# A change to a kernel

A Trainium2 kernel in Tile. Each change is traced through the code before it is run; then its result is given, and at the end why.

## The inputs

From the reference program:

~~~python
D_MODEL = 1024
BATCH = 1
SEQ = 256
DEPTH = 2
D_MIX = D_MODEL
D_LRU = 3 * D_MODEL // 8
D_RET = 3 * D_MODEL // 8
D_SSM = D_MIX - D_LRU - D_RET
LRU_HEADS = 6
LRU_BLOCK = D_LRU // LRU_HEADS
CONV_WIDTH = 4
LRU_C = 8.0
RET_HEADS = 6
RET_HEAD_DIM = D_RET // RET_HEADS
RET_CHUNK = 128
ROPE_BASE = 10000.0
SSM_GROUP = 16
SSM_GROUPS = D_SSM // SSM_GROUP
SSM_STATE = 64
D_FF = ((8 * D_MODEL // 3 + 255) // 256) * 256
N_IN = 2 * D_LRU + 4 * D_RET + D_SSM
SPLITS = (D_LRU, 2 * D_LRU, 2 * D_LRU + D_RET, 2 * D_LRU + 2 * D_RET,
          2 * D_LRU + 3 * D_RET, 2 * D_LRU + 4 * D_RET)
N_MOD = 9
DEEPNORM_ALPHA = (2.0 * DEPTH) ** 0.25
DEEPNORM_BETA = (8.0 * DEPTH) ** -0.25
MACARON_HALF = 0.5
LN_EPS = 1e-5
kernel_name = "hymba_style_lru_retention_s5_macaron_deepnorm"
F32 = jnp.float32
~~~

The reference program's inputs, by name, type and shape:

~~~text
x: float32 [1, 256, 1024]
c: float32 [1, 1024]
positions: int32 [1, 256]
ada_w: float32 [2, 1024, 9216]
ada_b: float32 [2, 9216]
ln_g: float32 [2, 3, 1024]
ln_b: float32 [2, 3, 1024]
ffn1_w1: float32 [2, 1024, 2816]
ffn1_w3: float32 [2, 1024, 2816]
ffn1_w2: float32 [2, 2816, 1024]
mix_w_in: float32 [2, 1024, 2560]
conv_w: float32 [2, 4, 384]
conv_b: float32 [2, 384]
lru_wa: float32 [2, 6, 64, 64]
lru_ba: float32 [2, 384]
lru_wx: float32 [2, 6, 64, 64]
lru_bx: float32 [2, 384]
lru_lam: float32 [2, 384]
ret_gn_g: float32 [2, 384]
ret_gn_b: float32 [2, 384]
ssm_lam_re: float32 [2, 16, 64]
ssm_lam_im: float32 [2, 16, 64]
ssm_log_step: float32 [2, 16]
ssm_b_re: float32 [2, 16, 64, 16]
ssm_b_im: float32 [2, 16, 64, 16]
ssm_c_re: float32 [2, 16, 16, 64]
ssm_c_im: float32 [2, 16, 16, 64]
ssm_d: float32 [2, 256]
ssm_w_glu: float32 [2, 256, 256]
ssm_b_glu: float32 [2, 256]
mix_w_out: float32 [2, 1024, 1024]
ffn2_w1: float32 [2, 1024, 2816]
ffn2_w3: float32 [2, 1024, 2816]
ffn2_w2: float32 [2, 2816, 1024]
~~~

## The kernel

This version passes the check below. Parts that the changes do not touch are left out, as marked.

~~~python
import math
from contextlib import ExitStack
import concourse.bass as bass
import concourse.tile as tile
from concourse import mybir
from concourse._compat import with_exitstack
F32 = mybir.dt.float32
F32R = mybir.dt.float32r
I32 = mybir.dt.int32
AF = mybir.ActivationFunctionType
ALU = mybir.AluOpType
PSUM = bass.MemoryType.PSUM
L, D, T, FF = 2, 1024, 256, 2816
KD = D // 128
H, DH, CH = 6, 64, 128
ALPHA = (2.0 * L) ** 0.25
EPS = 1e-5
MAGIC = 1.5 * 2.0 ** 23
TWO_PI = 2.0 * math.pi
PI_IN = 3.1415925
C_ID, C_MASK, C_QD, C_KD, C_INV, C_END = 0, 128, 896, 1280, 1286, 1318
R_LNG, R_LNB, R_CW, R_CB, R_BA, R_BX, R_LAM = 0, 24, 48, 60, 63, 66, 69
R_SD, R_BG, R_LR, R_LI, R_LS, R_C = 72, 74, 76, 84, 96, 104
def _cw_parts():
    import numpy as np
    parts, rest = [], TWO_PI
    for _ in range(3):
        m, e = math.frexp(rest)
        p = math.floor(m * 2 ** 11) / 2 ** 11 * 2.0 ** e
        parts.append(p)
        rest -= p
    parts.append(float(np.float32(rest)))
    return parts
CW = _cw_parts()
def _consts():
    import numpy as np
    c = np.zeros((128, C_END), np.float32)
    c[:, C_ID:C_ID + 128] = np.eye(128, dtype=np.float32)
    lg = np.log1p(-np.exp2(-5.0 - np.arange(H)))
    i = np.arange(CH, dtype=np.float64)
    diff = i[None, :] - i[:, None]
    m = np.where(diff[:, None, :] >= 0, np.exp(lg[None, :, None] * np.maximum(diff, 0)[:, None, :]), 0.0)
    c[:, C_MASK:C_QD] = (m[:, [0, 2, 4, 1, 3, 5]] * DH ** -0.5).reshape(128, H * CH)
    qd = np.exp(lg[:, None] * (i + 1.0)[None, :])
    for h in range(H):
        c[(h % 2) * 64:(h % 2) * 64 + 64, C_QD + (h // 2) * 128:C_QD + (h // 2) * 128 + 128] = qd[h]
    c[:, C_KD:C_INV] = (np.exp(lg[None, :] * (CH - 1 - i)[:, None]) * DH ** -0.5)
    half = DH // 2
    c[:, C_INV:C_END] = (10000.0 ** (-(np.arange(half, dtype=np.float32) / np.float32(half)).astype(np.float64)))[None, :]
    return c
FFN_SLOTS = 21
HB = 4
RB = 3
@with_exitstack
def trunk_kernel(ctx: ExitStack, tc: tile.TileContext, a: dict, cst: bass.AP, out: bass.AP):
    nc = tc.nc
    V, S, G, PE, SP = nc.vector, nc.scalar, nc.gpsimd, nc.tensor, nc.sync
    cp = ctx.enter_context(tc.tile_pool(name="cp", bufs=1))
    wp = ctx.enter_context(tc.tile_pool(name="wp", bufs=HB))
    s4 = ctx.enter_context(tc.tile_pool(name="s4", bufs=13))
    s2 = ctx.enter_context(tc.tile_pool(name="s2", bufs=12))
    sm = ctx.enter_context(tc.tile_pool(name="sm", bufs=8))
    pr = ctx.enter_context(tc.tile_pool(name="pr", bufs=4, space=PSUM))
    py = ctx.enter_context(tc.tile_pool(name="py", bufs=2, space=PSUM))
    dp = ctx.enter_context(tc.tile_pool(name="dp", bufs=1, space=bass.MemoryType.DRAM))
    def t4(shape, name, dt=F32):
        return s4.tile(shape, dt, tag="s4", name=name)
    def t2(shape, name, dt=F32):
        return s2.tile(shape, dt, tag="s2", name=name)
    def small(shape, name):
        return sm.tile(shape, F32, tag="sm", name=name)
    def tiny(shape, name):
        return sm.tile(shape, F32, tag="ti", name=name, bufs=10)
    def bank(name):
        return pr.tile([128, 512], F32, tag="r", name=name)
    def acc2(name):
        return py.tile([128, 1024], F32, tag="y", name=name)
    cs = cp.tile([128, C_END], F32, name="cs")
    ident = cs[:, C_ID:C_ID + 128]
    cond = cp.tile([128, KD], F32, name="cond")
    hpi = cp.tile([128, 1], F32, name="hpi")
    mhalf = cp.tile([128, 6], F32, name="mhalf")
    PT = cp.tile([128, L, 128], F32, name="PT")
    abT = cp.tile([128, L, 72], F32, name="abT")
    x_res = cp.tile([128, 2, D], F32, name="x_res")
    xTh = cp.tile([128, 2, KD, 128], F32R, name="xTh")
    xTl = cp.tile([128, 2, KD, 128], F32R, name="xTl")
    modFM = cp.tile([128, L, 12, KD], F32, name="modFM")
    SB = cp.tile([128, L, 3, 2, KD], F32, name="SB")
    rc = cp.tile([128, 2, 32], F32, name="rc")
    rs = cp.tile([128, 2, 2, 32], F32, name="rs")
    sp8 = cp.tile([128, 2, L, 3], F32, name="sp8")
    ssmq = cp.tile([128, L, 8, 3], F32, name="ssmq")
    cs8 = cp.tile([128, 2, L, 8, 8], F32, name="cs8")
    gates = cp.tile([128, 2, 3, 128], F32, name="gates")
    glu = cp.tile([128, 2, 256], F32, name="glu")
    gn = cp.tile([128, 2, 384], F32, name="gn")
    BT = cp.tile([128, 2, 2, 128], F32, name="BT")
    CT = cp.tile([128, 3, 8, 2, 16], F32, name="CT")
    gtd = {}
    def fm(l, row, n):
        return PT[:, l, row:row + n]
    def reduce_turns(x, k, u):
        V.tensor_scalar(k, x, 1.0 / (TWO_PI * u), MAGIC, op0=ALU.mult, op1=ALU.add)
        V.tensor_scalar(k, k, MAGIC, None, op0=ALU.subtract)
        for p in CW:
            V.scalar_tensor_tensor(out=x, in0=k, scalar=-p * u, in1=x, op0=ALU.mult, op1=ALU.add)
    def clamp_pi(x):
        V.tensor_scalar(x, x, PI_IN, -PI_IN, op0=ALU.min, op1=ALU.max)
    def cosine(dst, tmp, x):
        S.activation(tmp, x, AF.Abs)
        S.activation(dst, tmp, AF.Sin, bias=hpi, scale=-1.0)
    class Piece:
        def __init__(self, shape, src, nm, lo_eng):
            self.raw = wp.tile([128, 2048], F32, tag="raw", name=nm, bufs=RB)
            self.shape, self.nm, self.lo_eng = shape, nm, lo_eng
            n = shape[0] * shape[1]
            SP.dma_start(self.raw[:, :n].rearrange("p (k f) -> p k f", k=shape[0]), src)
        def convert(self):
            n = self.shape[0] * self.shape[1]
            hi = wp.tile([128, 2048], F32R, tag="wh", name=self.nm + "h")
            lo = wp.tile([128, 2048], F32R, tag="wl", name=self.nm + "l")
            S.copy(hi[:, :n], self.raw[:, :n])
            self.lo_eng.tensor_tensor(lo[:, :n], self.raw[:, :n], hi[:, :n].bitcast(F32), op=ALU.subtract)
            self.hi = hi[:, :n].rearrange("p (k f) -> p k f", k=self.shape[0])
            self.lo = lo[:, :n].rearrange("p (k f) -> p k f", k=self.shape[0])
    descs = []
    def add_desc(shape, src, nm, eng=None):
        descs.append((shape, src, nm, eng or V))
    def rows_k(w, r0, r1, c0, c1):
        return w[r0:r1, c0:c1].rearrange("(k p) f -> p k f", p=128)
    def ffn_descs(l, s):
        w1, w3, w2 = [a[f"ffn{1 if s == 0 else 2}_{n}"][l] for n in ("w1", "w3", "w2")]
        for c in range(5):
            for w, nm in ((w1, "w1"), (w3, "w3")):
                if l == s == 0 and (c == 0 or (c == 1 and nm == "w1")):
                    continue
                for h in range(2):
                    add_desc([4, 512], rows_k(w, h * 512, h * 512 + 512, 512 * c, 512 * c + 512), f"{nm}{l}{s}{c}{h}",
                             G if c == 0 and nm == "w3" else None)
            if c:
                for i in range(2):
                    r0 = 512 * (c - 1) + 256 * i
                    add_desc([2, 1024], rows_k(w2, r0, r0 + 256, 0, D), f"w2{l}{s}{c - 1}{i}")
        for w, nm in ((w1, "w1"), (w3, "w3")):
            add_desc([8, 256], rows_k(w, 0, D, 2560, FF), f"{nm}{l}{s}5")
        for i in range(3):
            r0 = 2048 + 256 * i
            add_desc([2, 1024], rows_k(w2, r0, r0 + 256, 0, D), f"w2{l}{s}4{i}")
    OUT_ORDER = [(0, 1), (6, 7), (2, 3), (4, 5)]
    def mixer_descs(l):
        win, wout = a["mix_w_in"][l], a["mix_w_out"][l]
        def cols(c0, nm, eng=None):
            add_desc([8, 256], rows_k(win, 0, D, c0, c0 + 256), f"{nm}{l}", eng)
        for i in range(3):
            cols(768 + 256 * i, f"wq{i}", G if i == 2 else None)
        cols(2304, "wus")
        for i in range(3):
            cols(256 * i, f"wl{i}")
        for i in range(3):
            cols(1536 + 256 * i, f"wv{i}", G)
        for k0, k1 in OUT_ORDER:
            add_desc([2, 1024], rows_k(wout, k0 * 128, k1 * 128 + 128, 0, D), f"wo{l}{k0}")
    for l in range(L):
        ffn_descs(l, 0)
        mixer_descs(l)
        ffn_descs(l, 2)
    st = {"next": 0, "live": 0}
    ready = []
    def load_next():
        ready.append(Piece(*descs[st["next"]]))
        st["next"] += 1
        st["live"] += 1
        return ready[-1]
    def pump():
        while st["live"] < HB and st["next"] < len(descs):
            load_next().convert()
    def take():
        if not ready:
            pump()
        return ready.pop(0)
    def release(n=1):
        st["live"] -= n
    evq, postq, finq, bgq, adaq, lateq = [], [], [], [], [], []
    rate = [0.0, 0.0]
    def run(q):
        items, q[:] = list(q), []
        for f in items:
            f()
    def set_bg(items, slots, wait=0):
        bgq.extend(items)
        rate[0] = len(bgq) / slots
        rate[1] = -wait * rate[0]
    def slot():
        run(evq)
        pump()
        rate[1] += rate[0]
        run(lateq)
        run(adaq)
        while rate[1] >= 1.0 and bgq:
            bgq.pop(0)()
            rate[1] -= 1.0
    def flush_bg():
        while bgq:
            bgq.pop(0)()
            run(adaq)
        run(adaq)
        run(lateq)
    def mm3(o, lh, ll, rh, rl, start, stop):
        PE.matmul(o, lh, rh, start=start, stop=False)
        PE.matmul(o, lh, rl, start=False, stop=False)
        PE.matmul(o, ll, rh, start=False, stop=stop)
    def add_cond(acc, raw, kk, first, on_v):
        ck = cond[:, kk:kk + 1]
        if first:
            S.activation(acc, raw, AF.Identity, scale=ck)
        elif on_v:
            V.scalar_tensor_tensor(out=acc, in0=raw, scalar=ck, in1=acc, op0=ALU.mult, op1=ALU.add)
        else:
            S.activation(raw, raw, AF.Identity, scale=ck)
            G.tensor_tensor(acc, acc, raw, op=ALU.add)
    def ada_vec(l, j, ring=False):
        box = {}
        def item(q):
            if ring:
                rr = wp.tile([128, 2048], F32, tag="raw", name=f"adar{l}_{j}_{q}", bufs=RB)
                rr = rr.rearrange("p (k f) -> p k f", k=2)
                SP.dma_start(rr, rows_k(a["ada_w"][l], q * 256, q * 256 + 256, j * D, (j + 1) * D))
                raws = [rr[:, k, :] for k in range(2)]
            else:
                raws = [t4([128, D], f"adaw{l}_{j}_{2 * q + k}") for k in range(2)]
                for k in range(2):
                    kk = 2 * q + k
                    SP.dma_start(raws[k], a["ada_w"][l, kk * 128:(kk + 1) * 128, j * D:(j + 1) * D])
            if ring:
                part(q, raws)
            else:
                adaq.append(lambda: part(q, raws))
        def part(q, raws):
            if q == 0:
                box["a"] = box["g"] = t4([128, D], f"ada{l}_{j}")
                if not ring:
                    box["g"] = t4([128, D], f"adg{l}_{j}")
            acc, acg = box["a"], box["g"]
            if q == 0:
                V.tensor_scalar(acc, raws[0], cond[:, 0:1], None, op0=ALU.mult)
            else:
                add_cond(acc, raws[0], 2 * q, False, True)
            add_cond(acg, raws[1], 2 * q + 1, q == 0 and not ring, False)
            if q == 3:
                (finq if ring else lateq).append(fin if ring else join)
        def join():
            G.tensor_tensor(box["a"], box["a"], box["g"], op=ALU.add)
            finq.append(fin)
        def fin():
            aa = box["a"]
            for h in range(2):
                ps = bank(f"adas{l}_{j}{h}")
                for k in range(4):
                    kk = 4 * h + k
                    PE.transpose(ps[:, k * 128:(k + 1) * 128], aa[:, kk * 128:(kk + 1) * 128], ident)
                V.tensor_reduce(modFM[:, l, j, 4 * h:4 * h + 4], ps.rearrange("p (k t) -> p k t", k=4),
                                axis=mybir.AxisListType.X, op=ALU.add)
            V.tensor_tensor(modFM[:, l, j, :], modFM[:, l, j, :], abT[:, l, 8 * j:8 * j + 8], op=ALU.add)
            if j % 3 == 2:
                finq.append(gate_row)
        def gate_row():
            pt = bank(f"gtt{l}_{j}")
            PE.transpose(pt[0:32, 0:128], modFM[:, l, j:j + 4, :].rearrange("p j k -> p (j k)"), ident)
            row = small([32, 128], f"gtr{l}_{j}")
            S.mul(row, pt[0:32, 0:128], 1.0 if j == 5 else 0.5)
            gtd[l, j // 3] = dp.tile([D], F32, name=f"gtd{l}_{j}")
            SP.dma_start(gtd[l, j // 3].rearrange("(k p) -> k p", p=128), row[0:8, :])
        return [lambda q=q: item(q) for q in range(4)]
    def ln_of(l, s):
        return (l, s - 1) if s else ((l - 1, 2) if l else None)
    def make_SB(l, s):
        sh, sc = modFM[:, l, 3 * s, :], modFM[:, l, 3 * s + 1, :]
        So, Bo = SB[:, l, s, 0, :], SB[:, l, s, 1, :]
        V.tensor_scalar(So, sc, 1.0, None, op0=ALU.add)
        prev = ln_of(l, s)
        if prev is None:
            V.tensor_copy(Bo, sh)
        else:
            pl, ps = prev
            V.tensor_tensor(Bo, So, fm(pl, R_LNB + 8 * ps, 8), op=ALU.mult)
            V.tensor_tensor(Bo, Bo, sh, op=ALU.add)
            V.tensor_tensor(So, So, fm(pl, R_LNG + 8 * ps, 8), op=ALU.mult)
    def scale_half(l, s, t, h, src, eng):
        m = t2([128, 4, 128], f"m{l}{s}{t}{h}")
        for k in range(4):
            kk = 4 * h + k
            Sk, Bk = SB[:, l, s, 0, kk:kk + 1], SB[:, l, s, 1, kk:kk + 1]
            sk = src[:, k * 128:(k + 1) * 128]
            if eng is V:
                V.tensor_scalar(m[:, k, :], sk, Sk, Bk, op0=ALU.mult, op1=ALU.add)
            else:
                S.activation(m[:, k, :], sk, AF.Identity, bias=Bk, scale=Sk)
        hi = xTh[:, t, 4 * h:4 * h + 4, :]
        if eng is V:
            V.tensor_copy(hi, m)
        else:
            S.copy(hi, m)
        return m
    def split_half(t, h, m):
        V.tensor_tensor(xTl[:, t, 4 * h:4 * h + 4, :], m, xTh[:, t, 4 * h:4 * h + 4, :].bitcast(F32), op=ALU.subtract)
    def to_features(l, s, t):
        pss = []
        for h in range(2):
            ps = bank(f"xt{l}{s}{t}{h}")
            for k in range(4):
                kk = 4 * h + k
                PE.transpose(ps[:, k * 128:(k + 1) * 128], x_res[:, t, kk * 128:(kk + 1) * 128], ident)
            pss.append(ps)
        ms = [scale_half(l, s, t, h, pss[h], (V, S)[h]) for h in range(2)]
        for h in range(2):
            split_half(t, h, ms[h])
    def bcast_row(src, nm):
        b = t4([128, D], nm)
        SP.dma_start(b, src.rearrange("(o f) -> o f", o=1).to_broadcast([128, D]))
        return b
    class End:
        def __init__(self, l, s, nxt):
            self.l, self.s, self.nxt = l, s, nxt
            self.gt = bcast_row(gtd[l, s], f"gt{l}{s}")
            self.g = bcast_row(a["ln_g"][l, s], f"lng{l}{s}")
            self.b = bcast_row(a["ln_b"][l, s], f"lnb{l}{s}")
        def norm(self, t, y):
            l, s = self.l, self.s
            xr = x_res[:, t, :]
            tm = t4([128, D], f"tm{l}{s}{t}")
            st_ = tiny([128, 2, 6], f"st{l}{s}{t}")
            V.tensor_tensor(tm, y, self.gt, op=ALU.mult)
            V.scalar_tensor_tensor(out=xr, in0=xr, scalar=ALPHA, in1=tm, op0=ALU.mult, op1=ALU.add)
            for h in range(2):
                V.bn_stats(st_[:, h, :], xr[:, h * 512:(h + 1) * 512])
            mv = tiny([128, 2], f"mv{l}{s}{t}")
            V.bn_aggr(mv, st_)
            rstd = tiny([128, 1], f"rstd{l}{s}{t}")
            V.tensor_scalar(mv[:, 1:2], mv[:, 1:2], EPS, None, op0=ALU.add)
            G.tensor_tensor(rstd, mv[:, 1:2], mhalf[:, 0:1], op=ALU.pow)
            nm = tiny([128, 1], f"nm{l}{s}{t}")
            V.scalar_tensor_tensor(out=nm, in0=mv[:, 0:1], scalar=-1.0, in1=rstd, op0=ALU.mult, op1=ALU.mult)
            V.tensor_scalar(xr[:, 0:512], xr[:, 0:512], mv[:, 0:1], rstd, op0=ALU.subtract, op1=ALU.mult)
            S.activation(xr[:, 512:1024], xr[:, 512:1024], AF.Identity, bias=nm, scale=rstd)
            if self.nxt is None:
                for h in range(2):
                    hs = slice(h * 512, (h + 1) * 512)
                    V.tensor_tensor(xr[:, hs], xr[:, hs], self.g[:, hs], op=ALU.mult)
                    V.tensor_tensor(xr[:, hs], xr[:, hs], self.b[:, hs], op=ALU.add)
                    SP.dma_start(out[0, t * 128:(t + 1) * 128, hs], xr[:, hs])
        def features(self, t):
            if self.nxt is None:
                return
            to_features(*self.nxt, t)
            xr = x_res[:, t, :]
            G.tensor_tensor(xr, xr, self.g, op=ALU.mult)
            G.tensor_tensor(xr, xr, self.b, op=ALU.add)
    def ffn(l, s, nxt, xT1, late, begin=None):
        widths = [512] * 5 + [256]
        y = []
        h1, h3, hb, sl, gT = {}, {}, {}, {}, {}
        def up(ps, t, p, ks, n):
            for k in ks:
                kk = k % p.hi.shape[1]
                mm3(ps[:, :n], xTh[:, t, k, :], xTl[:, t, k, :], p.hi[:, kk, :], p.lo[:, kk, :], k == 0, k == KD - 1)
        def silu(c, t):
            n = widths[c]
            sl[t] = t2([128, 512], f"sl{l}{s}{c}{t}")
            S.activation(sl[t][:, :n], h1[t][:, :n], AF.Silu)
        def gate(c, t):
            n = widths[c]
            g = sl[t]
            V.tensor_tensor(g[:, :n], h3[t][:, :n], g[:, :n], op=ALU.mult)
            postq.append(lambda: trans(c, t, g))
        def trans(c, t, g):
            n = widths[c]
            ps = bank(f"gp{l}{s}{c}{t}")
            for k in range(n // 128):
                PE.transpose(ps[:, k * 128:(k + 1) * 128], g[:, k * 128:(k + 1) * 128], ident)
            def evac():
                gh = t2([128, 512], f"gh{l}{s}{c}{t}", F32R)
                gl = t2([128, 512], f"gl{l}{s}{c}{t}", F32R)
                S.copy(gh[:, :n], ps[:, :n])
                V.tensor_tensor(gl[:, :n], ps[:, :n], gh[:, :n].bitcast(F32), op=ALU.subtract)
                gT[c, t] = (gh, gl)
            evq.append(evac)
        def down(c, t, p, i):
            gh, gl = gT[c, t]
            for kk in range(2):
                k = 2 * i + kk
                ks = slice(k * 128, (k + 1) * 128)
                for h in range(2):
                    hs = slice(h * 512, (h + 1) * 512)
                    mm3(y[t][:, hs], gh[:, ks], gl[:, ks], p.hi[:, kk, hs], p.lo[:, kk, hs],
                        c == 0 and k == 0, c == 5 and k == 1)
        if begin:
            begin((h1, h3, hb))
            for t in range(2):
                silu(0, t)
            for t in range(2):
                gate(0, t)
            h1.update(hb)
            evq.append(lambda: [silu(1, t) for t in range(2)])
        else:
            slot()
            p = [take() for _ in range(4)]
            for t in range(2):
                if t:
                    slot()
                h1[t] = bank(f"h1{l}{s}0{t}")
                up(h1[t], t, p[0], range(4), 512)
                if t:
                    release()
                up(h1[t], t, p[1], range(4, 8), 512)
                if t:
                    release()
                else:
                    xT1()
                evq.append(lambda t=t: silu(0, t))
                run(postq)
                slot()
                h3[t] = bank(f"h3{l}{s}0{t}")
                up(h3[t], t, p[2], range(4), 512)
                if t:
                    release()
                up(h3[t], t, p[3], range(4, 8), 512)
                if t:
                    release()
                evq.append(lambda t=t: gate(0, t))
                run(postq)
        for c in range(1, 5):
            n = widths[c]
            for hh, nm in ((h1, "h1"), (h3, "h3"))[1 if begin and c == 1 else 0:]:
                for half in range(2):
                    slot()
# ... lines 437 to 444 left out
                for t in range(2):
                    evq.append(lambda t=t, c=c, f=(silu if hh is h1 else gate): f(c, t))
            for i in range(2):
                slot()
                p = take()
                for t in range(2):
                    if len(y) < 2:
                        y.append(acc2(f"y{l}{s}{t}"))
                    down(c - 1, t, p, i)
                release()
# ... lines 455 to 466 left out
        for t in range(2):
# ... lines 468 to 473 left out
            run(postq)
            evq.append(lambda t=t: (silu(5, t), gate(5, t)))
            if t:
                release(2)
# ... lines 478 to 482 left out
        down(4, 0, q[1], 1)
        pump()
        q.append(take())
        down(5, 0, q[2], 0)
        end.norm(0, y[0])
# ... lines 488 to 497 left out
        end.norm(1, y[1])
        return lambda: end.features(1)
    pb = {}
    def param_exps():
        e, dt, x = [small([128, L, n], f"pe{i}") for i, n in enumerate((3, 8, 8))]
        mag = ssmq[:, :, :, 0]
        S.activation(e, PT[:, :, R_LAM:R_LAM + 3], AF.Abs)
        S.activation(e, e, AF.Exp, scale=-1.0)
        S.activation(dt, PT[:, :, R_LS:R_LS + 8], AF.Exp)
        G.tensor_tensor(x, PT[:, :, R_LR:R_LR + 8], dt, op=ALU.mult)
        S.activation(mag, x, AF.Exp)
        pb.update(e=e, dt=dt)
    def param_steps():
        lr, li = PT[:, :, R_LR:R_LR + 8], PT[:, :, R_LI:R_LI + 8]
        sh = [128, L, 8]
        def angles():
            ang, k = small([128, 64 + 8 * L], "ang"), small([128, 128], "angk")
            pb.update(ang=ang, k=k)
            posf = tiny([128, 2], "posf")
            V.tensor_copy(posf, pb["posi"][:, :, 0])
            for t in range(2):
                V.tensor_scalar(ang[:, 32 * t:32 * t + 32], cs[:, C_INV:C_END], posf[:, t:t + 1], None, op0=ALU.mult)
            V.tensor_tensor(ang[:, 64:].rearrange("p (l j) -> p l j", l=L), li, pb["dt"], op=ALU.mult)
            reduce_turns(ang, k[:, 0:64 + 8 * L], 4096.0)
        def angles2():
            ang = pb["ang"]
            reduce_turns(ang, pb["k"][:, 0:64 + 8 * L], 1.0)
            clamp_pi(ang)
        def powers():
            th = pb["ang"][:, 64:].rearrange("p (l j) -> p l j", l=L)
            an = pb["an"] = small([128, 8 * L * 8], "san")
            av = an.rearrange("p (l j n) -> p l j n", l=L, n=8)
            for n in range(8):
                V.tensor_scalar(av[:, :, :, n], th, float(2 ** n), None, op0=ALU.mult)
            reduce_turns(an, pb["k"], 1.0)
            clamp_pi(an)
        def sines():
            ang, ca, an, cav = pb["ang"], small([128, 64], "ca"), pb["an"], small([128, 128], "sca")
            rf = ang[:, 0:64].rearrange("p (t i) -> p t i", t=2)
            cosine(cs8[:, 0].rearrange("p l j n -> p (l j n)"), cav, an)
            S.activation(cs8[:, 1].rearrange("p l j n -> p (l j n)"), an, AF.Sin)
            cosine(rc, ca.rearrange("p (t i) -> p t i", t=2), rf)
            S.activation(rs[:, :, 1, :], rf, AF.Sin)
            S.mul(rs[:, :, 0, :], rs[:, :, 1, :], -1.0)
# ... lines 542 to 559 left out
        def softplus():
# ... lines 561 to 573 left out
            V.tensor_scalar(sp8[:, 1], nl, -8.0, None, op0=ALU.mult)
        return [angles, angles2, powers, sines, factors, softplus]
    class MixParams:
        pass
    def mix_params(l, P):
        box = {}
        def load():
# ... lines 581 to 593 left out
            for i, nm in enumerate(("ssm_c_re", "ssm_c_im")):
                cn = ld[:, 1 + i, :].rearrange("p (u d s) -> p u d s", u=2, d=2)
                src = a[nm][l].rearrange("(u g) h s -> (g h) u s", u=2)
                for d in range(2):
                    SP.dma_start(cn[:, :, d, :], src)
                box["c"].append(cn)
            box["E"] = [wk[:, i, :].rearrange("p (j g h) -> p j g h", g=2, h=16) for i in range(2)]
            box["p"] = [wk[:, 2 + i, :].rearrange("p (i j h) -> p i j h", i=2, h=16) for i in range(2)]
            for i in range(2):
                G.memset(box["E"][i], 0.0)
        def b_coef():
# ... lines 605 to 611 left out
            for par in range(2):
                ph = slice(par * 64, par * 64 + 64)
                V.tensor_tensor(box["E"][0][ph, :, par, :], pre[ph, 0], pim[ph, 1], op=ALU.subtract)
                V.tensor_tensor(box["E"][1][ph, :, par, :], pre[ph, 1], pim[ph, 0], op=ALU.add)
            finq.append(bc_trans)
        def bc_trans():
            for i in range(2):
# ... lines 619 to 635 left out
        def table_start():
            P.tcs = [t4([128, 8, 128], f"tc{l}"), t4([128, 8, 128], f"ts{l}")]
            G.memset(P.tcs[0][:, :, 0:1], 1.0)
            G.memset(P.tcs[1][:, :, 0:1], 0.0)
# ... lines 640 to 653 left out
        def table_decay():
            mg = t4([128, 8, 128], f"mg{l}")
            G.tensor_copy(mg, ssmq[:, l, :, 0:1].to_broadcast([128, 8, 128]))
            G.memset(mg[:, :, 0:1], 0.0)
            P.mg = mg
            P.mag = ssmq[:, l, :, 0:1]
            P.e128 = (cs8[:, 0, l, :, 7:8], cs8[:, 1, l, :, 7:8])
        def t_a():
            table_start()
            for n in range(5):
                table_step(n)
        return [load, b_coef, t_a, lambda: table_step(5), lambda: table_step(6), table_decay]
    def mixer(l, P, nxt, xT1, bg1, bg2):
        qk = [t4([128, 12, 64], f"qk{l}{t}") for t in range(2)]
        zq = [None, None]
        def mm_t(o, t, p):
            for k in range(KD):
                mm3(o, xTh[:, t, k, :], xTl[:, t, k, :], p.hi[:, k, :], p.lo[:, k, :], k == 0, k == KD - 1)
        def mm_f(o, p, cc):
            w = slice(cc * 128, (cc + 1) * 128)
            for k in range(KD):
                mm3(o, p.hi[:, k, w], p.lo[:, k, w], xTh[:, :, k, :], xTl[:, :, k, :], k == 0, k == KD - 1)
        def rot(t, c):
            zc = zq[t][:, c * 384:c * 384 + 384].rearrange("p (h r i) -> p h r i", r=2, i=32)
            cb = rc[:, t, :].rearrange("p (a b i) -> p a b i", a=1, b=1).to_broadcast([128, 6, 2, 32])
            A = t2([128, 6, 2, 32], f"ra{l}{t}{c}")
            B = t2([128, 6, 2, 32], f"rb{l}{t}{c}")
            V.tensor_tensor(A, zc, cb, op=ALU.mult)
            for r in range(2):
                sb = rs[:, t, r, :].rearrange("p (a i) -> p a i", a=1).to_broadcast([128, 6, 32])
                V.tensor_tensor(B[:, :, r, :], zc[:, :, 1 - r, :], sb, op=ALU.mult)
            G.tensor_tensor(qk[t][:, 6 * c:6 * c + 6, :].rearrange("p h (r i) -> p h r i", r=2), A, B, op=ALU.add)
# ... lines 686 to 700 left out
        for c in range(2):
            rot(0, c)
        set_bg(bg1, len(bg1))
        slot()
        zq[1] = acc2(f"zq{l}1")
# ... lines 706 to 712 left out
        def lru_in(i):
            bl[i] = bank(f"bl{l}{i}")
            p = take()
            for cc in range(2):
                mm_f(bl[i][:, cc * 256:(cc + 1) * 256], p, cc)
            release()
        def conv(j):
            S.activation(uc[:, j, :], up[:, j, 0:256], AF.Identity, bias=fm(l, R_CB + j, 1), scale=fm(l, R_CW + j, 1))
            for k in range(1, 4):
                V.scalar_tensor_tensor(out=uc[:, j, :], in0=up[:, j, k:k + 256], scalar=fm(l, R_CW + 3 * k + j, 1),
                                       in1=uc[:, j, :], op0=ALU.mult, op1=ALU.add)
        bb = [None] * 8
        def bu_mm(*js):
            for j in js:
                bb[j] = bank(f"bu{l}{j}")
                rr = slice(32 * (j % 4), 32 * (j % 4) + 32)
                for i in range(2):
                    PE.matmul(bb[j][:, i * 256:i * 256 + 256], BT[rr, i, j // 4, :], us[rr, j // 4, :])
# ... lines 731 to 761 left out
        def y_part(u, ch):
            if not ybox:
                ybox["y"] = bank(f"yssm{l}")
            yps = ybox["y"]
            js = slice(4 * u, 4 * u + 4)
            for n, (i, tab, ci) in enumerate(((0, tcv, 0), (1, tsv, 1), (0, tsv, 2), (1, tcv, 2))):
                p = t2([128, 4, 128], f"pr{l}{ch}{u}{n}")
                V.tensor_tensor(p, v[u][i][:, ch], tab[:, js, :], op=ALU.mult)
                for jj in range(4):
                    PE.matmul(yps[32 * jj:32 * jj + 32, u * 256 + ch * 128:u * 256 + ch * 128 + 128],
                              CT[:, ci, 4 * u + jj].rearrange("p g h -> p (g h)"), p[:, jj, :],
                              start=(n == 0), stop=(n == 3))
        def zq1(i):
            mm_t(zq[1][:, i * 256:(i + 1) * 256], 1, p[i])
            release()
# ... lines 777 to 809 left out
        def ret_T(t):
            for w_, dst, nm in ((0, qT, "qT"), (1, kT, "kT")):
                tp = bank(f"qkt{l}{t}{w_}")
                for i in range(3):
                    PE.transpose(tp[:, i * 128:(i + 1) * 128],
                                 qk[t][:, 6 * w_ + 2 * i:6 * w_ + 2 * i + 2, :].rearrange("p h d -> p (h d)"), ident)
                dst[t] = t2([128, 384], f"{nm}{l}{t}")
                S.copy(dst[t], tp[:, 0:384])
                if t == 1 and w_ == 0:
                    V.tensor_tensor(qTd, tp[:, 0:384], cs[:, C_QD:C_KD], op=ALU.mult)
        def ret_scores(t):
            sc = acc2(f"sc{l}{t}")
            for h in range(H):
                ph = slice((h % 2) * 64, (h % 2) * 64 + 64)
                hc = slice((h // 2) * 128, (h // 2) * 128 + 128)
                sc0 = (h % 2) * 512 + (h // 2) * 128
                PE.matmul(sc[:, sc0:sc0 + 128], kT[t][ph, hc], qT[t][ph, hc])
            pm[t] = t4([128, 2, 384], f"pm{l}{t}")
            for rr in range(2):
                V.tensor_tensor(pm[t][:, rr, :], sc[:, rr * 512:rr * 512 + 384],
                                cs[:, C_MASK + rr * 384:C_MASK + rr * 384 + 384], op=ALU.mult)
# ... lines 831 to 882 left out
        def put(k0, nk, src, ts=range(2)):
            for t in ts:
                hi = xTh[:, t, k0:k0 + nk, :]
                sv = src[:, :, t * 128:(t + 1) * 128]
                S.copy(hi, sv)
                V.tensor_tensor(xTl[:, t, k0:k0 + nk, :], sv, hi.bitcast(F32), op=ALU.subtract)
# ... lines 889 to 898 left out
        def ret_out(t):
            o = bank(f"o{l}{t}")
            if t == 1:
                for i in range(3):
                    PE.matmul(o[:, i * 128:(i + 1) * 128], qTd[:, i * 128:(i + 1) * 128],
                              kv[:, i].rearrange("p r e -> p (r e)"), start=(i == 0), stop=False)
            for h in range(H):
                hd = slice(h * 64, (h + 1) * 64)
                PE.matmul(o[:, hd], pm[t][:, h % 2, (h // 2) * 128:(h // 2) * 128 + 128], vv[t][:, hd],
                          start=(t == 0), stop=(t == 0 or h == H - 1))
            ov[t] = o[:, 0:384].rearrange("p (h d) -> p h d", d=64)
# ... lines 910 to 922 left out
        def gn_b(t):
            dv, var = dvs[t], vars_[t]
            V.tensor_tensor(dv, dv, var.to_broadcast([128, 6, 64]), op=ALU.mult)
            dvf = dv.rearrange("p h d -> p (h d)")
            G.tensor_tensor(dvf, dvf, gn[:, 0, :], op=ALU.mult)
            G.tensor_tensor(dvf, dvf, gn[:, 1, :], op=ALU.add)
        def ret_put(t):
            dvf = dvs[t].rearrange("p h d -> p (h d)")
            tp = bank(f"yrt{l}{t}")
            for i in range(3):
                PE.transpose(tp[:, i * 128:(i + 1) * 128], dvf[:, i * 128:(i + 1) * 128], ident)
            hi = xTh[:, t, 3:6, :]
            tv = tp[:, 0:384].rearrange("p (k t) -> p k t", k=3)
            S.copy(hi, tv)
            V.tensor_tensor(xTl[:, t, 3:6, :], tv, hi.bitcast(F32), op=ALU.subtract)
# ... lines 938 to 973 left out
        def outp(t, p, n, first, last):
            for i, k in enumerate(OUT_ORDER[n]):
                for h in range(2):
                    hs_ = slice(h * 512, (h + 1) * 512)
                    mm3(y[t][:, hs_], xTh[:, t, k, :], xTl[:, t, k, :], p.hi[:, i, hs_], p.lo[:, i, hs_],
                        first and i == 0, last and i == 1)
        p = take()
        for t in range(2):
# ... lines 982 to 991 left out
            outp(1, q[i], i + 1, False, i == 2)
            release()
            if i == 0:
                flush_bg()
                run(finq)
                make_SB(l, 2)
            if i == 1:
                end.features(0)
        end.norm(1, y[1])
        return lambda: end.features(1)
    row_tiles = {}
    def param_loads():
        r = row_tiles["r"] = t4([128, L, 128], "rows")
        ls = row_tiles["ls"] = tiny([128, L, 2, 1], "lsrow")
        G.memset(r, 0.0)
        todo = []
        for row, nm, n in ((R_LNG, "ln_g", 24), (R_LNB, "ln_b", 24), (R_CW, "conv_w", 12)):
            todo.append((r[row:row + n, :, :], a[nm].rearrange("l s (k p) -> (s k) l p", p=128)))
        for row, nm, n in ((R_CB, "conv_b", 3), (R_BA, "lru_ba", 3), (R_BX, "lru_bx", 3), (R_LAM, "lru_lam", 3),
                           (R_SD, "ssm_d", 2), (R_BG, "ssm_b_glu", 2)):
            todo.append((r[row:row + n, :, :], a[nm].rearrange("l (k p) -> k l p", p=128)))
        for row, nm in ((R_LR, "ssm_lam_re"), (R_LI, "ssm_lam_im")):
            todo.append((r[row:row + 8, :, :], a[nm].rearrange("l (j g) s -> j l (g s)", g=2)))
        pb["posi"] = sm.tile([128, 2, 1], I32, tag="posi", name="posi", bufs=1)
        todo.append((pb["posi"], a["positions"].rearrange("b (t p o) -> p (b t) o", p=128, o=1)))
        todo.append((ls[R_LS:R_LS + 8], a["ssm_log_step"].rearrange("l (j g o) -> j l g o", g=2, o=1)))
        return [lambda o=o, i=i: SP.dma_start(o, i) for o, i in todo]
    def param_transposes(pt):
        r, ls = row_tiles["r"], row_tiles["ls"]
        V.tensor_copy(r[R_LS:R_LS + 8].rearrange("j l (g s) -> j l g s", g=2),
                      ls[R_LS:R_LS + 8].to_broadcast([8, L, 2, 64]))
        for l in range(L):
            PE.transpose(pt[:, l * 128:(l + 1) * 128], r[:, l, :], ident)
        S.copy(PT.rearrange("p l r -> p (l r)"), pt[:, 0:L * 128])
    def ada_bias_load():
        r = row_tiles["a"] = t4([128, L, 128], "arows")
        G.memset(r, 0.0)
        SP.dma_start(r[0:72, :, :], a["ada_b"].rearrange("l (k p) -> k l p", p=128))
    def ada_bias_transpose():
        pt = bank("pta")
        for l in range(L):
            PE.transpose(pt[:, l * 128:(l + 1) * 128], row_tiles["a"][:, l, :], ident)
        S.copy(abT, pt[:, 0:L * 128].rearrange("p (l r) -> p l r", l=L)[:, :, 0:72])
    SECTIONS = [(0, 2), (2, 2), (4, 2), (6, 2)]
    G_SHARE = [4, 5, 5, 5]
    class StartPiece:
        def __init__(self, nm, nk, srcs):
            self.nm, self.nk = nm, nk
            self.raw = wp.tile([128, 2048], F32, tag="raw", name=nm, bufs=RB)
            self.hi = wp.tile([128, 2048], F32R, tag="wh", name=nm + "h")
            self.lo = wp.tile([128, 2048], F32R, tag="wl", name=nm + "l")
            for i, src in enumerate(srcs):
                SP.dma_start(self.part(self.raw, i), src)
        def part(self, x, i):
            n = self.nk * 512
            return x[:, i * n:(i + 1) * n].rearrange("p (k f) -> p k f", k=self.nk)
        def convert(self, i, eng):
            raw, hi, lo = [self.part(x, i) for x in (self.raw, self.hi, self.lo)]
            S.copy(hi, raw)
            eng.tensor_tensor(lo, raw, hi.bitcast(F32), op=ALU.subtract)
    def begin(hs):
        w1, w3 = a["ffn1_w1"][0], a["ffn1_w3"][0]
        cfm = tiny([128, KD, 1], "cfm")
        SP.dma_start(cfm, a["c"].rearrange("b (k p o) -> p (b k) o", p=128, o=1))
        SP.dma_start(ident, cst[:, C_ID:C_ID + 128])
        ada_bias_load()
        G.memset(mhalf, -0.5)
        G.memset(hpi, math.pi / 2)
        cth = tiny([128, KD], "cth")
        S.activation(cth, cfm[:, :, 0], AF.Tanh, scale=0.5)
        V.scalar_tensor_tensor(out=cond, in0=cth, scalar=1.0, in1=cfm[:, :, 0], op0=ALU.add, op1=ALU.mult)
        V.tensor_scalar(cond, cond, 0.5, None, op0=ALU.mult)
        xs = [t4([128, D], f"xs{t}") for t in range(2)]
        secs, params = [], param_loads()
        def load_section(n):
            k0, nk = SECTIONS[n]
            f0, f1 = k0 * 128, (k0 + nk) * 128
            raws = []
            for j in range(2):
                for q in range(2):
                    raw = t4([128, 4, f1 - f0], f"adaf{n}{j}{q}")
                    SP.dma_start(raw, rows_k(a["ada_w"][0], q * 512, q * 512 + 512, j * D + f0, j * D + f1))
                    raws += [raw[:, k, :] for k in range(4)]
                    for f in params[:2 if n else 0]:
                        f()
                        params.pop(0)
            if n == 0:
                for t in range(2):
                    SP.dma_start(x_res[:, t, :], a["x"][0, t * 128:(t + 1) * 128, :])
            p0 = StartPiece(f"ws{n}0", nk, [rows_k(w, f0, f1, 0, 512) for w in (w1, w3)])
            p1 = StartPiece(f"ws{n}1", nk, [rows_k(w1, f0, f1, 512, 1024)])
            acc = t2([128, 2, f1 - f0], f"adac{n}")
            acg = t2([128, f1 - f0], f"adag{n}")
            secs.append((raws, p0, p1, acc, acg))
        def ada_g(n):
            raws, _, _, _, acg = secs[n]
            for kk in range(G_SHARE[n]):
                add_cond(acg, raws[kk], kk, kk == 0, False)
        load_section(0)
        ada_bias_transpose()
        ada_g(0)
        for n, (k0, nk) in enumerate(SECTIONS):
            nf = nk * 128
            raws, p0, p1, acc, acg = secs[n]
            if n + 1 < len(SECTIONS):
                load_section(n + 1)
            todo = [[(0, kk) for kk in range(G_SHARE[n], 8)], [(1, kk) for kk in range(8)]]
            while todo[0] or todo[1]:
                for c in todo[:1] if n == 0 and todo[0] else todo:
                    if c:
                        j, kk = c.pop(0)
                        if kk == (0 if j else G_SHARE[n]):
                            V.tensor_scalar(acc[:, j, :], raws[8 * j + kk], cond[:, kk:kk + 1], None, op0=ALU.mult)
                        else:
                            add_cond(acc[:, j, :], raws[8 * j + kk], kk, False, True)
            if G_SHARE[n] < 8:
                V.tensor_tensor(acc[:, 0, :], acc[:, 0, :], acg, op=ALU.add)
            xt = []
            def x_trans(t):
                xt.append(acc2(f"xt{t}"))
                for k in range(KD):
                    PE.transpose(xt[t][:, k * 128:(k + 1) * 128], x_res[:, t, k * 128:(k + 1) * 128], ident)
            if n == 0:
                x_trans(0)
                S.copy(xs[0], xt[0])
                ps = bank("adas0")
            else:
                ps = acc2(f"adas{n}")
            for j in range(2):
                for k in range(nk):
                    src = acg if j == 0 and G_SHARE[n] == 8 else acc[:, j, :]
                    PE.transpose(ps[:, (j * nk + k) * 128:(j * nk + k + 1) * 128], src[:, k * 128:(k + 1) * 128], ident)
            if n == 0:
                x_trans(1)
            else:
                products(2, 1)
            p0.convert(0, G)
            if 0 < n < len(SECTIONS) - 1:
                ada_g(n + 1)
            if n == 0:
                S.copy(xs[1], xt[1])
                ha = acc2("h1001")
                hs[2].update({t: ha[:, t * 512:(t + 1) * 512] for t in range(2)})
                hs[0].update({t: bank(f"h1000{t}") for t in range(2)})
                hs[1].update({t: bank(f"h3000{t}") for t in range(2)})
            mo = modFM[:, 0, 0:2, k0:k0 + nk]
            V.tensor_reduce(mo, ps[:, 0:2 * nf].rearrange("p (j k t) -> p j k t", j=2, k=nk),
                            axis=mybir.AxisListType.X, op=ALU.add)
            V.tensor_tensor(mo, mo, abT[:, 0, 0:16].rearrange("p (j k) -> p j k", j=2)[:, :, k0:k0 + nk], op=ALU.add)
            V.tensor_scalar(SB[:, 0, 0, 0, k0:k0 + nk], modFM[:, 0, 1, k0:k0 + nk], 1.0, None, op0=ALU.add)
            ms = []
            for t in range(2):
                m = t2([128, nk, 128], f"m{n}{t}")
                for k in range(nk):
                    kk = k0 + k
                    Sk, Bk, sk = SB[:, 0, 0, 0, kk:kk + 1], modFM[:, 0, 0, kk:kk + 1], xs[t][:, kk * 128:(kk + 1) * 128]
                    if t == 0:
                        V.tensor_scalar(m[:, k, :], sk, Sk, Bk, op0=ALU.mult, op1=ALU.add)
                    else:
                        S.activation(m[:, k, :], sk, AF.Identity, bias=Bk, scale=Sk)
                (S.copy if t else V.tensor_copy)(xTh[:, t, k0:k0 + nk, :], m)
                ms.append(m)
            for t in range(2):
                sec = (slice(None), t, slice(k0, k0 + nk))
                V.tensor_tensor(xTl[sec], ms[t], xTh[sec].bitcast(F32), op=ALU.subtract)
            p0.convert(1, V)
            p1.convert(0, G)
            if n == 0:
                ada_g(1)
            if n == len(SECTIONS) - 1:
                for _ in range(2):
                    load_next()
            def products(i0, ni, n=n, k0=k0, nk=nk, p0=p0, p1=p1):
                for t in range(2):
                    for i in range(i0, i0 + ni):
                        p, pi = ((p0, 0), (p0, 1), (p1, 0))[i]
                        hi, lo = p.part(p.hi, pi), p.part(p.lo, pi)
                        for k in range(nk):
                            kk = k0 + k
                            mm3(hs[i][t], xTh[:, t, kk, :], xTl[:, t, kk, :], hi[:, k, :], lo[:, k, :],
                                kk == 0, kk == KD - 1)
            products(0, 2)
            if n == len(SECTIONS) - 2:
                param_transposes(ps[:, 512:1024])
                param_exps()
            if n == 0:
                G.memset(modFM[:, :, 2:12, :], 0.0)
                G.memset(gates, 0.0)
                G.memset(CT, 0.0)
        products(2, 1)
        for p in list(ready):
            p.convert()
        SP.dma_start(cs[:, C_MASK:C_END], cst[:, C_MASK:C_END])
    with tc.manual_schedule():
        Ps = [MixParams() for _ in range(L)]
        def ada(*mods, ring=False):
            return [f for l, j in mods for f in ada_vec(l, j, ring=ring)]
        def attach(items, extra):
            return [(lambda f=f, g=extra.get(i): (f(), g and g())) for i, f in enumerate(items)]
        def ffn_late(*todo):
            def f():
                run(finq)
                for x in todo:
                    make_SB(*x)
            return f
        nxt_feat = None
        for l in range(L):
            mp = mix_params(l, Ps[l])
            if l == 0:
                av = ada((0, 2), (0, 3), (0, 4), (0, 6))
                extra = dict(enumerate(param_steps()))
                extra.update({6: mp[0], 9: mp[1], 10: mp[2], 11: mp[3], 13: mp[4], 14: mp[5]})
                bg = attach(av, extra)
            else:
                bg = attach(ada((1, 3), (1, 4), (1, 6), (1, 7)), {2: mp[0], 4: mp[1], 6: mp[2], 8: mp[3], 10: mp[4], 12: mp[5]})
            set_bg(bg, *((FFN_SLOTS - 2, 2) if l == 0 else (FFN_SLOTS,)))
            nxt_feat = ffn(l, 0, (l, 1), nxt_feat, ffn_late((l, 1)), None if l else begin)
            nxt_feat = mixer(l, Ps[l], (l, 2), nxt_feat, ada((l, 5), ring=True),
                             ada((0, 7), ring=True) if l == 0 else [])
            if l == 0:
                bg = ada((0, 8), (1, 0), (1, 1), (1, 2))
                todo = [(1, 0)]
            else:
                bg, todo = ada((1, 8)), []
            set_bg(bg, FFN_SLOTS if l == 0 else 10)
            nxt_feat = ffn(l, 2, (l + 1, 0) if l + 1 < L else None, nxt_feat, ffn_late(*todo))
_INS = ['x', 'c', 'positions', 'ada_w', 'ada_b', 'ln_g', 'ln_b', 'ffn1_w1', 'ffn1_w3', 'ffn1_w2',
        'mix_w_in', 'conv_w', 'conv_b', 'lru_wa', 'lru_ba', 'lru_wx', 'lru_bx', 'lru_lam',
        'ret_gn_g', 'ret_gn_b', 'ssm_lam_re', 'ssm_lam_im', 'ssm_log_step', 'ssm_b_re', 'ssm_b_im',
        'ssm_c_re', 'ssm_c_im', 'ssm_d', 'ssm_w_glu', 'ssm_b_glu', 'mix_w_out',
        'ffn2_w1', 'ffn2_w3', 'ffn2_w2']
def kernel(**inputs):
    import numpy as np
    import concourse.bacc as bacc
    from concourse.bass_utils import run_bass_kernel_spmd
    nc = bacc.Bacc("TRN2", target_bir_lowering=False, num_devices=1, dynamic_dma_scratch_size=1024)
    arrays, aps = {}, {}
    for name in _INS:
        v = np.ascontiguousarray(inputs[name])
        arrays[f"in_{name}_dram"] = v
        aps[name] = nc.dram_tensor(f"in_{name}_dram", v.shape, mybir.dt.from_np(v.dtype), kind="ExternalInput").ap()
    c = _consts()
    arrays["in_cst_dram"] = c
    cst = nc.dram_tensor("in_cst_dram", c.shape, F32, kind="ExternalInput").ap()
    out = nc.dram_tensor("out_0_dram", (1, T, D), F32, kind="ExternalOutput").ap()
    with tile.TileContext(nc) as tc:
        trunk_kernel(tc, aps, cst, out)
    r = run_bass_kernel_spmd(nc, [arrays], core_ids=[0])
    return r.results[0]["out_0_dram"]
~~~

## The check

Each version is built for the chip and then run in the instruction-level simulator with its race detector on. The run must end, and the outputs must be finite and agree with the reference within bounds. A version can fail by a data race, a semaphore race, a deadlock, NaN or inf, wrong values, a read of memory that it has not written, or a refusal by the build. The simulator fills memory that was never written with NaN and refuses most reads of bytes that still belong to an earlier tile. Tile gives a tile its slot at its first write; tiles of one tag take their slots in the order in which the code first writes them, while other ready work may be reordered; a deadlock over slots is found when the kernel is built.

## Change 1, to the kernel above

~~~diff
--- before.py
+++ after.py
@@ -165,19 +165,25 @@
         ffn_descs(l, 0)
         mixer_descs(l)
         ffn_descs(l, 2)
-    st = {"next": 0, "live": 0}
-    ready = []
+    st = {"next": 0, "live": 0, "ring": 0}
+    loaded, ready = [], []
     def load_next():
-        ready.append(Piece(*descs[st["next"]]))
+        loaded.append(Piece(*descs[st["next"]]))
         st["next"] += 1
+    def convert_next():
+        if not loaded:
+            load_next()
+        ready.append(loaded.pop(0))
+        ready[-1].convert()
         st["live"] += 1
-        return ready[-1]
     def pump():
-        while st["live"] < HB and st["next"] < len(descs):
-            load_next().convert()
+        while st["live"] < HB and loaded:
+            convert_next()
+        while len(loaded) + st["ring"] < RB and st["next"] < len(descs):
+            load_next()
     def take():
         if not ready:
-            pump()
+            convert_next()
         return ready.pop(0)
     def release(n=1):
         st["live"] -= n
@@ -1179,8 +1185,8 @@
                 G.memset(gates, 0.0)
                 G.memset(CT, 0.0)
         products(2, 1)
-        for p in list(ready):
-            p.convert()
+        for _ in range(2):
+            convert_next()
         SP.dma_start(cs[:, C_MASK:C_END], cst[:, C_MASK:C_END])
     with tc.manual_schedule():
         Ps = [MixParams() for _ in range(L)]
~~~

### Trace

1. The hunks, in the diff's order.
 - `st` gains a key `"ring": 0`, and a list `loaded` is added beside `ready`.
 - `load_next` now appends the `Piece` to `loaded`. It touches tag "raw" (3 slots, `RB = 3`) and an SP DMA. It no longer counts `live` and returns nothing.
 - `convert_next` is new: it pops `loaded`, appends to `ready`, calls `convert()` (tags "wh" and "wl", 4 slots each, `HB = 4`) and adds 1 to `live`.
 - `pump` converts while `live < HB and loaded`, then loads while `len(loaded) + st["ring"] < RB`.
 - `take` calls `convert_next` when `ready` is empty.
 - The end of `begin` calls `convert_next()` twice instead of converting everything in `ready`.

2. Names and the hand-over in `begin`. In the last section `for _ in range(2): load_next()` puts descriptors 0 and 1 in `loaded`. The two `convert_next()` calls pop and convert them, giving `live` = 2 and `ready` = 2. Their raw DMAs come after all three `p0.convert`/`p1.convert` calls of that section, so every earlier raw reader is already written down. Nothing calls `load_next()` for its return value any more: `pump` was the only such user. This hunk closes.

3. Can `live` pass 4, so that a fifth "wh" tile is asked for while four are in use? `pump` is bounded by `live < HB`. `take` converts only when `ready` is empty, without a bound.
 Take the ordinary start of `ffn`, with `live` = 3, `ready` = 3 and `loaded` = 3. `pump` converts 1 (`live` = 4), then loads 1. `[take() for _ in range(4)]` uses the four in `ready`, and `live` stays 4.
 A fifth would need four pieces taken and unreleased at a further `take`, and there the old code would have found `pump` unwilling and popped an empty list. The sequence of takes and releases is unchanged, so the bound holds.

4. Raw slots for the weight pieces alone. After a `pump` with descriptors left, `loaded` holds exactly 3. The next load happens only after a `convert_next` has popped one, so the slot it wants belongs to a piece whose two readers, `S.copy(hi...)` and `lo_eng.tensor_tensor(lo...)`, stand earlier in the code. Those readers wait at most for a "wh" or "wl" slot, freed by matmuls that come before the matching `release`. All waits point backwards, so the weight stream by itself has no cycle.
 At the tail, `st["next"] < len(descs)` stops the loads, `loaded` drains, and the count of pieces is the same as before. That closes too.

5. Who else uses tag "raw"? `StartPiece` does, but only inside `begin`, before step 2's loads. `ada_vec` with `ring=True` does as well: `rr = wp.tile([128, 2048], F32, tag="raw", ..., bufs=RB)`, followed by `SP.dma_start(rr, ...)`. The new bound was evidently meant to leave room for it through `st["ring"]`. Is that counter ever raised? The diff sets it to 0 and reads it in `pump`. No other hunk touches it, and `item` is unchanged. The key did not exist in the earlier `st`, so unchanged code has no use for it. It stays 0, and `pump` always fills all three raw slots.

6. Run the first ring item. For l = 0 the mixer receives `bg1 = ada((0, 5), ring=True)`, four items. `set_bg(bg1, len(bg1))` sets `rate[0]` = 4/4 = 1.0 and `rate[1]` = 0. The next line is `slot()`.
 - `pump()` converts up to `live` = 4 and then loads until `len(loaded)` = 3. The descriptor list holds the rest of the mixer and all later FFN weights, so it is not exhausted. Call the three raw pieces A, B, C; none has its `convert()` written yet.
 - `rate[1] += 1.0` makes it 1.0, so one background item runs: `item(0)`.
 - `rr` is the fourth tile of a tag with 3 slots. Its first write, the SP DMA, needs a free slot, and A, B and C hold all three. A is free only after A's `S.copy` and its subtract.
 - Because `ring` is true, `part(q, raws)` is called at once. It writes `V.tensor_scalar(acc, raws[0], ...)`. Then `add_cond(acg, raws[1], 1, False, False)`, since `q == 0 and not ring` is False, writes `S.activation(raw, raw, AF.Identity, scale=ck)` and a G add.
 - A's `convert()` is written only at a later `pump` or `take`, as `S.copy(hi[:, :n], self.raw[:, :n])`.

7. Is there a way round the wait? The S queue holds the `S.activation` on `rr` first and A's `S.copy` after it. The Trainium skill's PSUM page gives ScalarE, VectorE and GpSimdE queues as strict FIFO. So the chain is: `rr`'s DMA waits for A's `S.copy`; that copy stands behind `S.activation` on `rr`; that activation waits for `rr`'s DMA. This is a cycle.
 Could another order of writes break it? Tiles of one tag are first written in code order, and A, B, C come before `rr`, so `rr` cannot take a slot earlier. The remaining escape would be moving A's `S.copy` ahead of the activation as ready work. The kernel is built under `with tc.manual_schedule():`, whose name says that the written order is the order kept. The escape is therefore not one to count on.

8. Compare the old code on the same spot. Its `pump` ran `load_next().convert()`, so every raw piece had its readers in the code before `rr` was asked for, and `rr` waited only on instructions already ahead of it. The difference is exactly the run-ahead of three without room for the ring. Layer 1's mixer repeats the pattern with `ada((1, 5), ring=True)`, and `bg2` for `(0, 7)` too.

9. Other failure kinds. No operand, engine or shape is new, and no pool grows: "raw", "wh" and "wl" keep their `bufs`. Data for each converted piece comes from its own DMA on `self.raw`, so no unwritten read appears.

10. Weighing. Steps 2 to 4 close. Steps 5 to 7 give a slot cycle at the first ring item of layer 0's mixer, which does not depend on the data or timing. It would be met when slots are assigned at build. The doubt left is whether the builder reorders A's copy ahead of the ring's activation. The forecast is a deadlock over the "raw" slots.

Verdict before the run: it deadlocks (chance of passing: 6 in 100).

### Result

The version deadlocked.

~~~text
DeadlockException: Deadlock detected!
Tile adar0_5_0_2226 (needed by I-2227, InstDMACopy from kernel.py::234) is waiting for a slot of tag 'raw' of pool 'wp' (bufs=3); all of that tag's slots are held by wl10_2021, wl20_2056, wv00_2224.
Tile bl00_2381 (needed by I-2382, InstMatmult from kernel.py::216) is waiting for a slot of tag 'r' of pool 'pr' (bufs=4); all of that tag's slots are held by bu00_2261, bu01_2264, bu02_2316, bu03_2319.
If the tiles on a line above must be live at the same time, raise bufs= for their tag or give some of them another tag.
  line 1243, in kernel: with tile.TileContext(nc) as tc:
~~~

## Trying a fix

Steps 5 to 7 found this: `adar0_5_0_2226` is the ring tile of step 6, and A, B, C are `wl10_2021`, `wl20_2056`, `wv00_2224`. The second wait, `bl00_2381`, follows from it. The ring needs one reserved slot from before the first item's `pump` until `flush_bg`.

~~~diff
--- before.py
+++ after.py
@@ -707,4 +707,5 @@
         for c in range(2):
             rot(0, c)
+        st["ring"] = 1
         set_bg(bg1, len(bg1))
         slot()
@@ -1002,4 +1003,5 @@
                 run(finq)
                 make_SB(l, 2)
+                st["ring"] = 0
             if i == 1:
                 end.features(0)
~~~

`wv00_2224` was loaded just before `adar0_5_0_2226`, so the raised count now refuses it and only `wl10`, `wl20` stay unconverted. Each ring tile gets all its readers at once, so the third slot serves every item in both layers, and `bg2` too. No pool grows. The doubt lies in left-out lines: where `bg2` is set, or another user of tag "raw". The wait on `bl00_2381` should vanish with the first. Chance of passing: 88 in 100.

The patched version passed the check.

The pass bears out the reservation in both layers' mixers; that `bg2` is set inside the span rested on left-out lines. The patched version was not run on a chip. The patch cures the fault for the check, since the ring's slot is really kept free. It gives up the third piece loaded ahead from `set_bg` until after `make_SB(l, 2)`, even between items. Neither hunk was tested alone.

## Why change 1 failed

A tile of a full tag must not wait for a reader that stands, on an in-order queue, behind an instruction that itself waits for that tile. The rule follows from tiles of one tag being first written in code order and, under `tc.manual_schedule()`, from each engine's instructions keeping the order in which they are written. Before the change, `load_next().convert()` protected these lines: each piece's copy and subtract were in the code before `rr` was asked for.

On a chip. The build stops while the instructions are being ordered, so no program exists and nothing reaches a chip.

The trace in hindsight. Steps 5 to 7 decided it, and they hold: the counter stays 0, three raw pieces lie unconverted, and the first ring tile is the fourth. The rate of 1.0 makes the first `slot()` after `set_bg` run `item(0)`.

Step 7 left one doubt, that A's `S.copy` might be reordered ahead, and rested on the name `manual_schedule`, a guess. The result settles that no such escape occurred. The trace did not foresee the second line of the message, a wait for a PSUM bank; it went away with the first in the patched version. The failing run shows nothing of step 8's later sites, `(0, 7)` and `(1, 5)`. The patched version passes with them in the kernel and the counter raised at the start of each mixer's ring items.

To carry over. When a change separates loading into a shared slot ring from the code that consumes it, list every other user of that tag and check that its slot is reserved, or that the holders' readers are written before its own. A reservation counter that is read needs a line that raises it, before the load that it is to hold back.
